# A change to a kernel

A Trainium2 kernel in raw Bass. Each change is traced through the code before it is run; then its result is given, and at the end why.

## The inputs

From the reference program:

~~~python
D_MODEL = 1024
BATCH = 1
SEQ = 256
DEPTH = 2
CHUNK = 64
Q_BLOCK = 128
NORM_EPS = 1e-6
DA_HEADS = 4
DA_DK = 64
DA_DV = 2 * DA_DK
HG_HEADS = 4
HG_DK = 128
HG_DV = 128
ML_HEADS = 4
ML_DK = 128
ML_DV = 128
ML_CONV = 4
N_BRANCH = 3
BRANCH_W = 512
D_FF = 2816
N_EXPERTS = 8
TOP_K = 2
N_DENSE = (DEPTH + 1) // 2
N_MOE = DEPTH // 2
A_QK = DA_HEADS * DA_DK
COLS = (('a_q1', A_QK), ('a_q2', A_QK), ('a_k1', A_QK), ('a_k2', A_QK),
        ('a_v', DA_HEADS * DA_DV),
        ('b_q', HG_HEADS * HG_DK), ('b_f', HG_HEADS * HG_DK),
        ('b_i', HG_HEADS * HG_DV), ('b_g', HG_HEADS * HG_DV),
        ('c_qk', 2 * ML_HEADS * ML_DK), ('c_v', ML_HEADS * ML_DV),
        ('c_o', ML_HEADS * ML_DV), ('c_i', ML_HEADS), ('c_f', ML_HEADS),
        ('gate', N_BRANCH * D_MODEL))
COL_NAMES = tuple(n for n, _ in COLS)
COL_OFFSETS = tuple(int(v) for v in np.cumsum([s for _, s in COLS])[:-1])
D_IN = sum(s for _, s in COLS)
HEAD_DIM = 64
BLOCK = 128
def setup_inputs(seed=0):
    out = dict(first_inputs(seed))
    for name, value in second_inputs(seed + 1).items():
        if name != "x":
            out[name + "_2"] = value
    return out
def setup_inputs(seed=0):
    import zlib
    import numpy as np
    out = dict(_drawn_inputs(seed))
    spreads = {}
    factors = {'norm1_w': 4.677,
     'norm2_w': 2.999,
     'c_conv_b': 6.889,
     'a_qnorm_w': 8.0,
     'a_knorm_w': 7.431,
     'a_lambda_q1': 4.753,
     'a_lambda_k1': 4.701,
     'a_lambda_q2': 5.926,
     'a_lambda_k2': 5.13,
     'a_subln_w': 8.0,
     'b_lb_logits': 3.675,
     'b_gnorm_w': 8.0,
     'c_igate_b': 64.0,
     'c_norm_w': 8.0,
     'moe_router_b': 6.972,
     'norm_g_2': 8.0,
     'fox_q_norm_2': 8.0,
     'fox_k_norm_2': 8.0,
     'dsw_q_norm_2': 8.0,
     'dsw_k_norm_2': 8.0}
    for name, (base, spread) in spreads.items():
        noise = np.random.default_rng([zlib.crc32(name.encode()), seed]).standard_normal(out[name].shape)
        drawn = base * np.exp(spread * noise) if base else spread * noise
        out[name] = __import__('jax').numpy.asarray(drawn.astype(out[name].dtype))
    for name, factor in factors.items():
        out[name] = (out[name] * factor).astype(out[name].dtype)
    return out
~~~

## The kernel

This version passes the check below. Parts that the changes do not touch are left out, as marked.

~~~python
import math
from contextlib import ExitStack, contextmanager
import numpy as np
import concourse.bass as bass
from concourse import mybir
F32 = mybir.dt.float32
I32 = mybir.dt.int32
ACT = mybir.ActivationFunctionType
ALU = mybir.AluOpType
X = mybir.AxisListType.X
P = 128
D = 1024
KC = D // P
T = 2
S = T * P
DEPTH = 2
UNIT = 2048
UC = UNIT // KC
RING = 11
RING_MIX = 7
D_FF = 2816
FG = D_FF // UC
NE = 8
EXPERT_UNITS = 3 * FG
EPS = 1e-6
NEG = -1e30
HEADS = 4
# ... lines 28 to 31 left out
QUADS = 4
# ... lines 33 to 47 left out
for _name, _n in [("c", KC), ("bmod", 2 * 48), ("n1", 2 * KC), ("n2", 2 * KC), ("router", KC * NE),
# ... lines 49 to 51 left out
    COLS[_name] = (sum(n for _, n in COLS.values()), _n)
N_COLS = sum(n for _, n in COLS.values())
ROWS = {}
# ... lines 55 to 69 stand in the diff
    after = [("fox", 0, j) for j in range(4 * QUADS)] + [("foxo", 0, j) for j in range(4)]
    after += [("dsw", 0, j) for j in range((3 * DG + 1) * QUADS)] + [("dswo", 0, j) for j in range(4)]
    return before, experts, after
def ring_plan():
# ... lines 74 to 88 stand in the diff
    def __init__(self, sem):
        self.sem, self.n, self.turn = sem, 0, 0
    def more(self, n=1):
        self.n += n
        return self.sem, self.n + self.turn
    def at(self, n):
        return self.sem, n + self.turn
@contextmanager
def turns(eng, times, per):
    with eng.Fori(0, times) as i:
# ... lines 99 to 102 left out
        for c, n in per.items():
            assert c.n - start[c] == n, (c.sem, c.n - start[c], n)
            c.turn, c.n = 0, start[c] + n * times
# ... lines 106 to 111 stand in the diff
            return ctx.enter_context(nc.sbuf_tensor(name, list(shape), dt))
        def sem(name):
            return ctx.enter_context(nc.semaphore(name))
        ring = sb("ring", P, RING, UNIT)
        W = ring[:, RING_MIX:RING, :].rearrange("p a b -> p (a b)")
        x = sb("x_rows", P, T, D)
        hT = sb("hT", P, KC, S)
        RW = 2560
        RA = sb("RA", P, T, RW)
        RB = sb("RB", P, T, RW)
        YT = sb("YT", P, 3, HEADS, S)
        QT2 = sb("QT2", P, 3072)
        gates_row = sb("gates_row", P, 2, D)
        colt = sb("colt", P, N_COLS)
        rowt = sb("rowt", P, N_ROWS)
        ident = sb("ident", P, P)
        ones = sb("ones", P, P)
        tri = sb("tri", P, P)
        causal = sb("causal", P, S)
        causalT = sb("causalT", P, P)
        dist = sb("dist", P, S)
        lev = sb("lev", P, len(LEVELS), P)
# ... lines 134 to 147 stand in the diff
        sinr = sb("sinr", P, T, ROT)
        posi = sb("posi", P, T, dt=I32)
        idx = sb("idx", P, S, dt=I32)
        idx2 = sb("idx2", P, S, dt=I32)
        iotaf = sb("iotaf", P, P)
        most = sb("most", P, 1, dt=I32)
        negS = small[:, 192:200]
        sumS = small[:, 200:208]
        recS = small[:, 208:216]
# ... lines 157 to 162 stand in the diff
            return colt[:, o:o + n]
        def row(name):
            o, n = ROWS[name]
            return rowt[:, o:o + n]
        landed = [sem(f"landed{s}") for s in range(RING)]
        unit_done = sem("unit_done")
        burst_for_dve = sem("burst_for_dve")
        burst_for_act = sem("burst_for_act")
        dve_took = sem("dve_took")
        act_took = sem("act_took")
        dve_gave_pe = sem("dve_gave_pe")
        act_gave_pe = sem("act_gave_pe")
        dve_gave_act = sem("dve_gave_act")
        act_gave_dve = sem("act_gave_dve")
        dve_step = sem("dve_step")
# ... lines 178 to 188 stand in the diff
        stages = ["mix0", "ffn0", "mix1", "moe", "fox", "dsw"]
        last = stages.index(stop) if stop else len(stages) - 1
        gain = {unit_done: EXPERT_UNITS, burst_for_act: FG + 1, burst_for_dve: 4,
                act_took: 2 * FG + 1, dve_took: FG + 5, dve_gave_pe: 2, dve_step: 12}
        full = {}
        def bank_of(eng, key, turn=None):
            bank, s, v = full[key]
            eng.wait_ge(s, v if turn is None else turn * gain[s] + v)
            return bank
        A_QT = W[:, 0:2048].rearrange("p (b s) -> p b s", b=8)
        A_SQ = W[:, 2048:3072]
        COND = W[:, 3072:4096].rearrange("p (k n) -> p k n", k=KC)
# ... lines 201 to 230 left out
        moe_sum = RB[:, :, 1024:2048]
# ... lines 232 to 241 left out
        ATT = [(t, h) for t in range(T) for h in range(4)]
        block = ctx.enter_context(nc.Block())
        @block.tensor
        def _(pe):
# ... lines 246 to 248 left out
            from_dve, from_act = Count(dve_gave_pe), Count(act_gave_pe)
            freed = {}
            state = {"unit": 0, "U": 0, "T": 0, "S": 0}
            def free(bank):
                if bank in freed:
                    c, n = freed[bank]
                    pe.wait_ge(*c.at(n))
# ... lines 256 to 261 left out
            def need(key):
                who, n = ticket[key]
                pe.wait_ge(*took[who].at(n))
            def next_bank(kind):
                banks = {"U": [0, 1], "T": [2, 3], "S": [4, 6]}[kind]
                b = banks[state[kind] % 2]
                state[kind] += 1
                free(b)
                if kind == "S":
                    free(b + 1)
                return b
            def landed_unit(turn=None, base_fill=None):
                u = state["unit"]
                state["unit"] += 1
                s, fill, _ = plan[u]
                if turn is None:
                    pe.wait_ge(landed[s], 16 * fill)
# ... lines 279 to 284 stand in the diff
                b = next_bank("U")
                for t in range(tiles):
                    for k in range(KC):
                        m = pe.matmul(ps[:, b, t * UC:(t + 1) * UC], lhs[:, k, t * P:(t + 1) * P],
                                      ring[:, s, k * UC:(k + 1) * UC], start=k == 0, stop=k == KC - 1)
                m.then_inc(unit_done, 1)
                unit_full(who, [b], key)
# ... lines 292 to 295 left out
            def finish(m, who, banks, key):
                c, sem_ = (for_dve, burst_for_dve) if who == "dve" else (for_act, burst_for_act)
                c.more()
                m.then_inc(sem_, 1)
                full[key] = (banks[0], sem_, c.n)
                taken_by(who, banks, key)
# ... lines 302 to 306 left out
            def norm_T(tag, src):
                for t in range(T):
                    pe.wait_ge(*from_dve.more())
                    for g in range(2):
# ... lines 311 to 316 stand in the diff
                    b = next_bank("U")
                    for k in range(KC):
                        m = pe.matmul(ps[:, b, 0:UC], COND[:, k, :], ring[:, s, k * UC:(k + 1) * UC],
                                      start=k == 0, stop=k == KC - 1)
                    m.then_inc(unit_done, 1)
                    unit_full("dve", [b], ("mod", l, j))
            def diff_attention(l):
                QT = A_QT
                for t in range(T):
                    pe.wait_ge(*from_dve.more())
# ... lines 327 to 330 left out
                for t in range(T):
                    nk = (t + 1) * P
                    def score(h):
# ... lines 334 to 339 left out
                        finish(m, "dve", [b], ("aS", l, t, h))
                    score(0)
                    bo = 5 + 2 * t
# ... lines 343 to 350 stand in the diff
                        need(("aA", l, t, h))
                        if h == 0:
# ... lines 353 to 358 left out
            def y_T(l, br):
                for t in range(T):
                    pe.wait_ge(*from_dve.more())
                    transposes("dve", ("yT", l, br, t), [(Y_A, Y_B, Y_C)[br][:, t, i, :] for i in range(4)])
            def hgrn(l):
                Qb, Kb, Qp, Kp, att, attx = B_Q, B_K, B_QP, B_KP, B_ATT, B_ATTX
                for i in range(2):
                    for t in range(T):
# ... lines 367 to 377 stand in the diff
                    for t in range(T):
                        b = next_bank("S")
                        for h in range(HEADS):
# ... lines 381 to 384 left out
                pe.wait_ge(*from_dve.more())
# ... lines 386 to 411 left out
            def mlstm(l):
# ... lines 413 to 433 left out
                for h in range(HEADS):
                    b = next_bank("S")
                    pe.matmul(ps[:, b, 0:S], QK[:, 4 + h, 0:P], QK[:, h, :], start=True, stop=True)
                    m = pe.matmul(ps[:, b, S:S + P], QK[:, 4 + h, P:S], QK[:, h, P:S], start=True, stop=True)
                    finish(m, "dve", [b, b + 1], ("cw", l, h))
                    gates(l, range(min(6 + h, C_UNITS), min(7 + h, C_UNITS)))
                    need(("cw", l, h))
                    Wt = C_W
                    vv = lambda t_: RA[:, t_, 1024 + h * CV:1024 + (h + 1) * CV]
                    b = next_bank("T")
# ... lines 444 to 447 left out
            def merge(l, br):
                need(("yT", l, br, T - 1))
                for j in range(2):
# ... lines 451 to 456 left out
                    m.then_inc(unit_done, 1)
                    unit_full("dve", [b, b + 1], ("branch", l, br, j))
            def project(tag, src_ready):
                for t in range(T):
                    pe.wait_ge(*from_dve.more())
                    for g in range(2):
                        transposes("act", (tag, t, g), [src_ready(t, 4 * g + i) for i in range(4)])
                need((tag, T - 1, 1))
# ... lines 465 to 479 stand in the diff
                y_T(l, 1)
                mlstm(l)
                merge(l, 0)
                gates(l, range(8, 12))
# ... lines 484 to 489 stand in the diff
                for g in range(2):
                    b = next_bank("T")
# ... lines 492 to 507 left out
            def swiglu(l, turn=None):
                tiles = T if turn is None else 1
                def down(g):
# ... lines 511 to 520 left out
                    m.then_inc(unit_done, 1)
# ... lines 522 to 527 left out
                for g in range(FG):
# ... lines 529 to 532 left out
                    if turn is not None and g == 2:
                        pe.wait_ge(*from_dve.more())
                        transposes("act", ("spread", l), [pick_w[:, t, :] for t in range(T)])
                    if turn is not None and g == FG - 1:
# ... lines 537 to 542 stand in the diff
                    taken_by("dve", [4 + 2 * t, 5 + 2 * t], ("y", l, t))
                if turn is not None:
                    scatter(l)
            def ffn(l):
# ... lines 547 to 556 left out
                pe.wait_ge(*from_dve.more())
# ... lines 558 to 567 left out
                pe.wait_ge(unit_done, done.n)
                pe.wait_ge(most_known, 1)
                more = pe.value_load(most[0:1, 0:1], min_val=0, max_val=S)
                before = {c: c.n for c in (done, for_act, for_dve)}
                with pe.If(more > P):
                    experts(2)
                with pe.Else():
                    for c, n in before.items():
                        pe.sem_inc(c.sem, c.n - n)
            def all_taken():
                for c in took.values():
                    pe.wait_ge(c.sem, c.n)
                freed.clear()
            def experts(l):
# ... lines 582 to 587 left out
                with turns(pe, NE, {c: gain[c.sem] for c in
# ... lines 589 to 630 left out
            def fox():
# ... lines 632 to 640 left out
                pe.wait_ge(*from_dve.more())
# ... lines 642 to 647 left out
                def turn_rows(qd):
                    QA = F_QA
                    pe.wait_ge(*from_dve.more())
# ... lines 651 to 662 left out
            def dsw():
# ... lines 664 to 666 left out
                def turn_rows(qd):
                    rows = (RA, RB)[qd % 2]
                    pe.wait_ge(*from_dve.more())
# ... lines 670 to 695 left out
            state["end"] = state["unit"]
            ticket["units"] = state["unit"]
        @block.sync
# ... lines 699 to 706 stand in the diff
            units = ticket["units"]
            def kind(u):
                return 0 if u is None else 2 if u >= n_before else 1
# ... lines 710 to 717 stand in the diff
            while u < min(units, n_before):
                load(u)
                u += 1
            def expert_loads(base):
                for k in range(RING):
                    load(base + k, n_before + k)
# ... lines 724 to 730 stand in the diff
                for k in range((NE - 1) * EXPERT_UNITS + RING, n_experts):
                    load(base + k, n_before + k)
            if units > n_before:
                expert_loads(n_before)
                for s in range(RING):
                    sp.wait_ge(landed[s], 16 * max(f for s_, f, _ in plan[:n_before + n_experts] if s_ == s))
                sp.wait_ge(most_known, 1)
# ... lines 738 to 740 left out
                with sp.Else():
                    for s in range(RING):
                        sp.sem_inc(landed[s], 16 * (n_experts // RING))
                for u in range(n_before + 2 * n_experts, units):
                    load(u, u - n_experts)
            for t in range(T):
                sp.wait_ge(out_ready, 1)
                sp.dma_start(out_d[t * P:(t + 1) * P, :], x[:, t, :]).then_inc(out_written, 16)
            sp.wait_ge(out_written, 16 * T)
        @block.gpsimd
        def _(pool):
            n = [0]
            def link(ins):
                n[0] += 1
                ins.then_inc(pool_step, 1)
                pool.wait_ge(pool_step, n[0])
            link(pool.memset(ones[:, :], 1.0))
            link(pool.memset(ident[:, :], 0.0))
            link(pool.affine_select(out=ident[:, :], in_=ident[:, :], compare_op=ALU.not_equal, fill=1.0,
                                    base=0, pattern=[[-1, P]], channel_multiplier=1))
            link(pool.affine_select(out=tri[:, :], in_=ones[:, :], compare_op=ALU.is_ge, fill=0.0,
                                    base=0, pattern=[[1, P]], channel_multiplier=-1))
            link(pool.memset(causal[:, :], 0.0))
            link(pool.affine_select(out=causal[:, P:S], in_=causal[:, P:S], compare_op=ALU.is_ge, fill=NEG,
                                    base=0, pattern=[[-1, P]], channel_multiplier=1))
            link(pool.memset(causalT[:, :], 0.0))
            link(pool.affine_select(out=causalT[:, :], in_=causalT[:, :], compare_op=ALU.is_ge, fill=NEG,
                                    base=0, pattern=[[1, P]], channel_multiplier=-1))
            link(pool.memset(sel[:, :, :], 0.0))
            link(pool.affine_select(out=sel[:, :, :], in_=sel[:, :, :], compare_op=ALU.not_equal, fill=1.0,
                                    base=0, pattern=[[-1, HEADS], [0, P]], channel_multiplier=1))
# ... lines 772 to 774 left out
            link(pool.affine_select(out=dist[:, P:S], in_=dist[:, P:S], compare_op=ALU.is_ge, fill=0.0,
                                    base=0, pattern=[[-1, P]], channel_multiplier=1))
            link(pool.affine_select(out=dmask[:, 0, 0:P], in_=dmask[:, 0, 0:P], compare_op=ALU.is_ge, fill=0.0,
                                    base=0, pattern=[[1, P]], channel_multiplier=-1))
            link(pool.tensor_tensor(dist[:, P:S], dist[:, P:S], dmask[:, 0, 0:P], ALU.add))
            link(pool.affine_select(out=dist[:, P + 64:S], in_=dist[:, P + 64:S], compare_op=ALU.is_ge,
                                    fill=-NEG, base=-64, pattern=[[0, 64]], channel_multiplier=1))
# ... lines 782 to 791 left out
            pool.memset(junk[:, :], 0.0).then_inc(masks_made, 1)
        @block.scalar
        def _(act):
            step, took = Count(act_step), Count(act_took)
            gave_pe, gave_dve = Count(act_gave_pe), Count(act_gave_dve)
            from_dve = Count(dve_gave_act)
            def link(ins, c=step):
                ins.then_inc(c.sem, 1)
                act.wait_ge(*c.more())
            def fn(out, in_, func, **kw):
                return nc.scalar.activation(out, in_, func, **kw)
            def taken(key):
                who, n = ticket[key]
                act.wait_ge({"dve": dve_took, "act": act_took}[who], n)
            def rows_out(key, dst, func=ACT.Copy, turn=None):
                b = bank_of(act, key, turn)
                tiles = dst.shape[1]
                link(fn(dst, ps[:, b, 0:tiles * UC].rearrange("p (t c) -> p t c", t=tiles), func), took)
# ... lines 810 to 812 left out
            def root(a):
                act.wait_ge(*from_dve.more())
                link(fn(a, a, ACT.Sqrt), gave_dve)
            def norm_T(first=False):
                if not first:
                    act.wait_ge(*from_dve.more())
                for t in range(T):
                    link(fn(RB[:, t, 0:D], x[:, t, :], ACT.Square, accum_out=ssx[:, t:t + 1]), gave_dve)
                root(ssx)
# ... lines 822 to 828 left out
            def constants():
                act.wait_ge(*from_dve.more())
                link(fn(lamt[:, 0:4], small[:, 0:4], ACT.Exp), gave_dve)
                act.wait_ge(*from_dve.more())
                link(fn(lbc[:, 2, :], lbc[:, 3, :], ACT.Sigmoid, scale=-1.0))
                softplus_of_minus_abs(lbc[:, 4, :], lbc[:, 3, :], gave_dve)
                act.wait_ge(*from_dve.more())
                link(fn(sinr[:, :, :], sinr[:, :, :], ACT.Sin))
                link(fn(cosr[:, :, :], cosr[:, :, :], ACT.Sin), gave_dve)
            def diff_attention(l):
                root(meansq[:, 0:32])
                for t in range(T):
                    nk = (t + 1) * P
                    for h in range(HEADS):
                        act.wait_ge(*from_dve.more())
                        link(fn(A_E[:, 0:nk], A_S[:, 0:nk], ACT.Exp, bias=negS[:, 0:1],
# ... lines 845 to 850 stand in the diff
                if j < 4:
                    rows_out(("c", l, j), RA[:, :, j * UC:(j + 1) * UC])
# ... lines 853 to 864 left out
            def hgrn(l):
# ... lines 866 to 870 left out
                if l > 0:
                    act.wait_ge(*from_dve.more())
# ... lines 873 to 875 left out
                for i in range(len(LEVELS)):
                    act.wait_ge(*from_dve.more())
# ... lines 878 to 883 left out
                act.wait_ge(*from_dve.more())
# ... lines 885 to 892 left out
            def mlstm(l):
# ... lines 894 to 899 left out
                act.wait_ge(*from_dve.more())
                link(fn(C_EM4, C_EM4, ACT.Exp, scale=-1.0), gave_pe)
                act.wait_ge(*from_dve.more())
                link(fn(C_QK, C_QK, ACT.Silu), gave_pe)
                for h in range(HEADS):
                    act.wait_ge(*from_dve.more())
# ... lines 906 to 917 left out
            def mixer(l):
                norm_T(first=l == 0)
                for j in range(6):
# ... lines 921 to 929 stand in the diff
                project(f"m{l}")
            def swiglu(l, turn=None):
                tiles = T if turn is None else 1
# ... lines 933 to 936 left out
                    rows_out(("w1", l, g), gate_h[:, g % 2, 0:tiles * UC].rearrange("p (t c) -> p t c", t=tiles),
                             ACT.Silu, turn)
# ... lines 939 to 943 left out
            def ffn(l):
# ... lines 945 to 948 left out
                act.wait_ge(*from_dve.more())
                link(fn(comb[:, :, :], comb[:, :, :], ACT.Exp), gave_dve)
                def experts(l):
# ... lines 952 to 956 left out
                before = took.n
                with act.If(more > P):
                    experts(2)
                with act.Else():
                    act.sem_inc(act_took, took.n - before)
# ... lines 962 to 966 left out
            def attention(groups, tag, qd, name, units, turned):
                def exps(n):
                    t, _ = ATT[n]
                    act.wait_ge(*from_dve.more())
# ... lines 971 to 1015 left out
            mixer(0)
# ... lines 1017 to 1025 stand in the diff
            if want("fox"):
                fox()
            if want("dsw"):
                dsw()
        @block.vector
        def _(dve):
# ... lines 1032 to 1037 stand in the diff
                dve.wait_ge(*c.more())
            def taken(key, turn=None):
                _, n = ticket[key]
                dve.wait_ge(act_took, n if turn is None else turn * gain[act_took] + n)
            def tt(out, a, b, op, c=step):
                link(v.tensor_tensor(out, a, b, op), c)
            def ts(out, a, s1, s2, op0, op1=None, c=step):
                if op1 is None:
                    link(v.tensor_scalar(out, a, s1, None, op0), c)
                else:
                    link(v.tensor_scalar(out, a, s1, s2, op0, op1), c)
            def stt(out, a, s_, b, op0, op1, c=step):
                link(v.scalar_tensor_tensor(out, a, s_, b, op0, op1), c)
# ... lines 1051 to 1063 left out
            def norm_T(tag, scale, shift, between=None):
                for t in range(T):
                    dve.wait_ge(*from_act.more())
                inverse_root(ssx, D)
                for t in range(T):
                    ts(RB[:, t, 0:D], x[:, t, :], ssx[:, t:t + 1], None, ALU.mult, c=gave_pe)
                if between:
                    between()
                for t in range(T):
                    for g in range(2):
                        b = bank_of(dve, (tag, t, g))
                        for i in range(4):
                            k = 4 * g + i
                            o, src = hT[:, k, t * P:(t + 1) * P], ps[:, b, i * P:(i + 1) * P]
                            c = took if i == 3 else step
                            if shift is None:
                                ts(o, src, scale[:, k:k + 1], None, ALU.mult, c=c)
                            else:
                                ts(o, src, scale[:, k:k + 1], shift[:, k:k + 1], ALU.mult, ALU.add, c=c)
            def constants():
# ... lines 1084 to 1124 left out
                ts(w, cosr[:, :, :], math.pi, -two_pi, ALU.is_gt, ALU.mult)
                tt(cosr[:, :, :], cosr[:, :, :], w, ALU.add)
                ts(cosr[:, :, :], cosr[:, :, :], 3.1415925, -3.1415925, ALU.min, ALU.max)
# ... lines 1128 to 1148 stand in the diff
                for t in range(T):
                    square_sums(meansq[:, 4 * t:4 * t + 4], Y[:, t, :, :].rearrange("p h d -> p (h d)"),
                                sq[:, 0:512], HEADS, HD)
# ... lines 1152 to 1162 left out
            def diff_attention(l):
# ... lines 1164 to 1177 left out
                for t in range(T):
                    nk = (t + 1) * P
                    for h in range(HEADS):
# ... lines 1181 to 1186 left out
                        link(v.reciprocal(recS[:, 0:2], sumS[:, 0:2]))
                        tt(recS[:, 1:2], recS[:, 1:2], lamt[:, 4 + l:5 + l], ALU.mult)
# ... lines 1189 to 1201 stand in the diff
                if l > 0:
                    for h in range(HEADS):
                        ts(B_QP[:, h, :], B_E[:, h, :], lbc[:, 3, h:h + 1], None, ALU.subtract)
# ... lines 1205 to 1248 left out
            def mlstm(l):
# ... lines 1250 to 1275 left out
                for h in range(HEADS):
                    stt(C_G[:, 0:P], C_M[:, h, 0:P], -1.0, causalT[:, :], ALU.mult, ALU.add)
# ... lines 1278 to 1283 stand in the diff
                    o = ps[:, b, :].rearrange("p (t c) -> p t c", t=T)
                    den = small[:, 272:274]
# ... lines 1286 to 1311 left out
            def add_rows(tag, gate=None):
                tmp = RB[:, :, 2048:2304]
                for j in range(4):
                    b = bank_of(dve, (tag, j))
                    if gate is None:
                        link(v.tensor_copy(tmp, view(b, T, UC)), took)
                    else:
                        g = gate[:, j * UC:(j + 1) * UC].unsqueeze(1).broadcast_to([P, T, UC])
                        tt(tmp, view(b, T, UC), g, ALU.mult, c=took)
                    o = x[:, :, j * UC:(j + 1) * UC]
                    tt(o, o, tmp, ALU.add, c=gave_act if j == 3 else step)
            def mixer(l):
# ... lines 1324 to 1336 stand in the diff
                hgrn(l)
                mlstm(l)
                merge(l, 0)
                y_T(l, 2, col("cnorm", l))
# ... lines 1341 to 1347 stand in the diff
                    taken(("w1", l, g), turn)
                    b = bank_of(dve, ("w3", l, g), turn)
                    tt(hid[:, g % 2, 0:tiles, :], view(b, tiles, UC),
# ... lines 1351 to 1356 stand in the diff
                       c=gave_pe if t else step)
            def picked(l, name, turn=None):
                for g in range(2):
# ... lines 1360 to 1367 stand in the diff
                link(v.tensor_copy(w9[:, :, 0:NE], w_all))
                link(v.memset(w9[:, :, NE:NE + 1], 0.0))
                picks(0)
                picked(l, "pick0")
                with turns(dve, NE, {c: gain[c.sem] for c in (took, step, gave_pe)}) as i:
# ... lines 1373 to 1383 left out
                    for t in range(T):
                        b = bank_of(dve, ("back", l, t), i)
# ... lines 1386 to 1400 stand in the diff
                lg = ps[:, b, 0:T * NE].rearrange("p (t e) -> p t e", t=T)
                tt(comb[:, :, :], lg, row("rb").unsqueeze(1).broadcast_to([P, T, NE]), ALU.add, c=took)
# ... lines 1403 to 1431 left out
                before = {c: c.n for c in (took, step, gave_pe)}
                with dve.If(more > P):
                    experts(2)
                with dve.Else():
# ... lines 1436 to 1442 stand in the diff
                dve.wait_ge(*from_act.more())
                def score(n):
# ... lines 1445 to 1563 left out
            v.memset(junk[:, 0:1], 0.0).then_inc(out_ready, 1)
# ... lines 1565 to 1569 left out
def lay_out(inp):
    before, experts, after = stream_plan()
# ... lines 1572 to 1574 left out
    starts = {n: [c for lo, hi in spans for c in range(lo, hi, UC)]
              for n, spans in (("a", W_IN_A), ("b", W_IN_B), ("c", W_IN_C))}
# ... lines 1577 to 1583 stand in the diff
        elif name == "gate":
            stream[u] = unit_of(w_in[l], W_IN_GATE + j * UC)
        elif name == "branch":
# ... lines 1587 to 1602 left out
    def put(name, a, lo=0):
# ... lines 1604 to 1642 left out
~~~

## The check

Each version is built for the chip and then run in the instruction-level simulator with its race detector on. The run must end, and the outputs must be finite and agree with the reference within bounds. A version can fail by a data race, a semaphore race, a deadlock, NaN or inf, wrong values, a read of memory that it has not written, or a refusal by the build. The simulator fills memory that was never written with NaN and refuses most reads of bytes that still belong to an earlier tile.

## Change 1, to the kernel above

~~~diff
--- before.py
+++ after.py
@@ -55,15 +55,22 @@
 for _name, _n in [("lam", 2 * 4 * AK), ("rb", NE), ("foxbf", 16), ("dswg", 2 * DG * 64)]:
     ROWS[_name] = (sum(n for _, n in ROWS.values()), _n)
 N_ROWS = sum(n for _, n in ROWS.values())
+FFN_PARTS = [([(0, j) for j in range(20, 24)] + [(1, j) for j in range(24)])[(3 * g + 1) * (g > 0):3 * g + 4]
+             for g in range(FG - 1)]
 def stream_plan():
     def mixer(l):
-        parts = [("mod", 0, 8), ("a", 0, 6), ("b", 0, 8), ("mod", 8, 24), ("c", 0, 8), ("gate", 0, 8),
-                 ("branch", 0, 2), ("gate", 8, 12), ("branch", 2, 6), ("out", 0, 4)]
-        return [(name, l, j) for name, lo, hi in parts for j in range(lo, hi)]
+        first = [("mod", l, j) for j in range(8)] if l == 0 else []
+        pairs = [(name, l, j + o) for j in range(8) for name, o in (("b", 0), ("part", 8))[:2 - l]]
+        late = [("part", l, j) for j in range(16, 20)] if l == 0 else []
+        parts = [("gate", 0, 8), ("branch", 0, 2), ("gate", 8, 12), ("branch", 2, 6), ("out", 0, 4)]
+        return (first + [("a", l, j) for j in range(6)] + pairs + [("c", l, j) for j in range(8)] + late
+                + [(name, l, j) for name, lo, hi in parts for j in range(lo, hi)])
     def ffn(name, e):
         u = [("w1" + name, e, 0), ("w3" + name, e, 0)]
         for g in range(1, FG):
             u += [("w1" + name, e, g), ("w3" + name, e, g), ("w2" + name, e, g - 1)]
+            if name == "f":
+                u += [("part", *p) for p in FFN_PARTS[g - 1]]
         return u + [("w2" + name, e, FG - 1)]
     before = mixer(0) + ffn("f", 0) + mixer(1)
     experts = [u for e in range(NE) for u in ffn("m", e)]
@@ -74,15 +81,18 @@
     before, experts, after = stream_plan()
     experts = experts * 2
     fills, last, out = [0] * RING, [None] * RING, []
-    at = 0
-    for name, _, _ in before + experts + after:
-        n = RING if name[:2] in ("w1", "w2", "w3") else RING_MIX
+    at, freed = 0, {"part": 0, "": 0}
+    for name, l, j in before + experts + after:
+        in_ffn = name[:2] in ("w1", "w2", "w3") or (name == "part" and (l == 1 or j >= 20))
+        n = RING if in_ffn else RING_MIX
         if out and n != kind:
             at = 0
         kind, s = n, at % n
         fills[s] += 1
         out.append((s, fills[s], last[s]))
-        last[s] = len(out) - 1
+        who = name if name in freed else ""
+        freed[who] += 1
+        last[s] = (len(out) - 1, who, freed[who])
         at += 1
     return out
 class Count:
@@ -106,6 +116,12 @@
 def two_blocks(nc, stream, cols_d, rows_d, bgate_d, x_d, pos_d, out_d, stop=None):
     n_before, n_experts, n_after = (len(u) for u in stream_plan())
     plan = ring_plan()
+    names = stream_plan()[0]
+    part_units = {(l, j): u for u, (name, l, j) in enumerate(names) if name == "part"}
+    n_parts = len(part_units)
+    parts_order = list(dict.fromkeys((l, j // 4) for l, j in part_units))
+    parts_at = {p: n for n, p in enumerate(parts_order)}
+    parts_by = {g: [(l, j // 4) for l, j in (FFN_PARTS[g - 2] if g >= 2 else []) if j % 4 == 3] for g in range(FG)}
     ctx = ExitStack()
     with ctx:
         def sb(name, *shape, dt=F32):
@@ -134,14 +150,15 @@
         dmask = sb("dmask", P, DG, S)
         sel = sb("sel", HEADS, HEADS, P)
         cond = sb("cond", P, KC)
-        modc = sb("modc", P, 48)
-        A1 = sb("A1", P, KC)
-        A2 = sb("A2", P, KC)
+        modc_l = [sb(f"modc{l}", P, 48) for l in range(DEPTH)]
+        A1_l = [sb(f"A1{l}", P, KC) for l in range(DEPTH)]
+        A2_l = [sb(f"A2{l}", P, KC) for l in range(DEPTH)]
         junk = sb("junk", P, P)
         small = sb("small", P, 512)
         lamt = sb("lamt", P, 8)
         lbc = sb("lbc", P, 6, HEADS)
         qc66 = sb("qc66", P, 2)
+        part_sum = sb("part_sum", P, 4 * UC)
         aT_sb = sb("aT_sb", P, 2, P)
         comb = sb("comb", P, T, NE)
         cosr = sb("cosr", P, T, ROT)
@@ -157,6 +174,8 @@
         meansq = small[:, 128:176]
         ssx = small[:, 448:450]
         ps = ctx.enter_context(nc.psum_tensor("ps", [P, 8, 512], F32))
+        PART = [part_sum[:, :], QT2[:, 2048:3072]]
+        gates_l = [gates_row[:, :, :], QT2[:, 0:2048].rearrange("p (a b) -> p a b", a=2)]
         psS = [ps[:, 4:6, :].rearrange("p a b -> p (a b)"), ps[:, 6:8, :].rearrange("p a b -> p (a b)")]
         def col(name, lo=0, n=1):
             o = COLS[name][0] + lo
@@ -178,11 +197,11 @@
         act_step = sem("act_step")
         pool_step = sem("pool_step")
         most_known = sem("most_known")
+        part_done = sem("part_done")
         masks_made = sem("masks_made")
         inputs_in = sem("inputs_in")
         bgate_in = sem("bgate_in")
         work_free = sem("work_free")
-        gates_free = sem("gates_free")
         out_ready = sem("out_ready")
         out_written = sem("out_written")
         ticket = {}
@@ -279,6 +298,8 @@
                 else:
                     pe.wait_ge(landed[s], turn * (16 * 3) + 16 * fill)
                 return s
+            def skip_unit():
+                state["unit"] += 1
             def rows_unit(who, key, turn=None, tiles=T, lhs=None):
                 lhs = hT if lhs is None else lhs
                 s = landed_unit(turn)
@@ -311,6 +332,21 @@
                         transposes("dve", (tag, t, g),
                                    [src[:, t, (4 * g + i) * P:(4 * g + i + 1) * P] for i in range(4)])
                 need((tag, T - 1, 1))
+            def mod_spread(l, part):
+                pe.wait_ge(part_done, 4 * parts_at[l, part] + 4)
+                acc = PART[parts_at[l, part] % 2]
+                if part in (2, 5):
+                    for i in range(2):
+                        b = next_bank("T")
+                        m = pe.matmul(ps[:, b, :], ones[:, :], acc[:, 512 * i:512 * (i + 1)],
+                                      start=True, stop=True)
+                        finish(m, "dve", [b], ("modp", l, part, i))
+                else:
+                    b = next_bank("T")
+                    for i in range(8):
+                        m = pe.matmul(ps[:, b, i:i + 1], acc[:, i * P:(i + 1) * P], ones[:, 0:1],
+                                      start=True, stop=True)
+                    finish(m, "dve", [b], ("modp", l, part, 0))
             def mod(l, units):
                 for j in units:
                     s = landed_unit()
@@ -343,8 +379,12 @@
                     for h in range(HEADS):
                         if h + 1 < HEADS:
                             score(h + 1)
-                        n = 8 + 2 * (HEADS * t + h)
-                        mod(l, range(n, n + 2))
+                        n = HEADS * t + h
+                        rows_unit("act", ("b", l, n))
+                        if l == 0:
+                            skip_unit()
+                        if l == 0 and n == 5:
+                            mod_spread(0, 2)
                         pe.wait_ge(*from_dve.more())
                         a = A_W[:, h % 2, :]
                         transposes("act", ("aA", l, t, h), [a[:, i * P:(i + 1) * P] for i in range(t + 1)])
@@ -367,11 +407,16 @@
                         transposes("act", ("bT", l, i, t),
                                    [RB[:, t, 512 * i + j * P:512 * i + (j + 1) * P] for j in range(4)])
                 y_T(l, 0)
+                if l == 0:
+                    mod_spread(0, 3)
                 rows_unit("act", ("c", l, 0))
                 for n in range(len(LEVELS) + 1):
                     if n + 1 < C_UNITS:
                         rows_unit("act", ("c", l, n + 1))
                     else:
+                        if l == 0:
+                            for _ in range(4):
+                                skip_unit()
                         gates(l, range(0, 1))
                     pe.wait_ge(*from_dve.more())
                     q, k = (Qb, Kb) if n == 0 else (Qp, Kp)
@@ -465,15 +510,13 @@
                 for j in range(4):
                     rows_unit("dve", (tag + "o", j))
             def mixer(l):
-                pe.wait_ge(*from_dve.more())
-                mod(l, range(8))
                 if l == 0:
+                    pe.wait_ge(*from_dve.more())
+                    mod(l, range(8))
                     pe.wait_ge(masks_made, 1)
                 norm_T(f"n1{l}", RB)
                 for j in range(6):
                     rows_unit("act", ("a", l, j))
-                for j in range(8):
-                    rows_unit("act", ("b", l, j))
                 diff_attention(l)
                 hgrn(l)
                 gates(l, range(2, 3))
@@ -484,6 +527,8 @@
                 y_T(l, 2)
                 merge(l, 1)
                 merge(l, 2)
+                if l == 0:
+                    mod_spread(0, 4)
                 project(f"m{l}", lambda t, i: RA[:, t, i * P:(i + 1) * P])
             def gather(l, first):
                 pe.wait_ge(*from_dve.more())
@@ -537,6 +582,11 @@
                         gather(l, False)
                     if g >= 1:
                         down(g - 1)
+                    if turn is None and g >= 1:
+                        for _ in FFN_PARTS[g - 1]:
+                            skip_unit()
+                        for part in parts_by[g]:
+                            mod_spread(*part)
                 turn_rows(FG - 1)
                 down(FG - 1)
                 for t in range(tiles):
@@ -699,8 +749,9 @@
         def _(sp):
             sp.dma_start(colt[:, :], cols_d).then_inc(inputs_in, 16)
             sp.dma_start(rowt[:, :], rows_d.broadcast_to([P, N_ROWS])).then_inc(inputs_in, 16)
-            sp.dma_start(gates_row[:, :, :].rearrange("p a b -> p (a b)"),
-                         bgate_d[0:1, :].broadcast_to([P, 2 * D])).then_inc(bgate_in, 16)
+            for l in range(DEPTH):
+                sp.dma_start(gates_l[l].rearrange("p a b -> p (a b)"),
+                             bgate_d[l:l + 1, :].broadcast_to([P, 2 * D])).then_inc(bgate_in, 16)
             sp.dma_start(posi[:, :], pos_d).then_inc(inputs_in, 16)
             for t in range(T):
                 sp.dma_start(x[:, t, :], x_d[t * P:(t + 1) * P, :]).then_inc(inputs_in, 16)
@@ -710,8 +761,8 @@
             def load(u, at=None):
                 s, _, prev = plan[u]
                 if prev is not None:
-                    sp.wait_ge(unit_done, prev + 1)
-                if s >= RING_MIX and kind(u) != kind(prev):
+                    sp.wait_ge(part_done if prev[1] else unit_done, prev[2])
+                if s >= RING_MIX and kind(u) != kind(prev and prev[0]):
                     sp.wait_ge(work_free, kind(u))
                 sp.dma_start(ring[:, s, :], stream[u if at is None else at, :, :]).then_inc(landed[s], 16)
             u = 0
@@ -724,7 +775,7 @@
                 with sp.Fori(0, NE - 1) as i:
                     for k in range(EXPERT_UNITS):
                         s = plan[base + RING + k][0]
-                        sp.wait_ge(unit_done, i * EXPERT_UNITS + (base + k + 1))
+                        sp.wait_ge(unit_done, i * EXPERT_UNITS + (base - n_parts + k + 1))
                         sp.dma_start(ring[:, s, :],
                                      stream[bass.ds(i * EXPERT_UNITS + (n_before + RING + k), 1), :, :]
                                      .squeeze(0)).then_inc(landed[s], 16)
@@ -845,6 +896,9 @@
                                 accum_out=sumS[:, 0:1]))
                         link(fn(A_E[:, nk:2 * nk], A_S[:, nk:2 * nk], ACT.Exp, bias=negS[:, 1:2],
                                 accum_out=sumS[:, 1:2]), gave_dve)
+                        n = HEADS * t + h
+                        rows_out(("b", l, n), RB[:, :, n * UC:(n + 1) * UC],
+                                 ACT.Silu if n in (2, 3, 6, 7) else ACT.Copy)
                         blocks_out(("aA", l, t, h), aT_sb[:, 0:t + 1, :], t + 1)
                 root(meansq[:, 0:8])
             def c_rows(l, j):
@@ -921,9 +975,6 @@
                     if l == 0 and j == 2:
                         constants()
                     rows_out(("a", l, j), RA[:, :, j * UC:(j + 1) * UC])
-                for j in range(8):
-                    rows_out(("b", l, j), RB[:, :, j * UC:(j + 1) * UC],
-                             ACT.Silu if j in (2, 3, 6, 7) else ACT.Copy)
                 diff_attention(l)
                 hgrn(l)
                 mlstm(l)
@@ -1017,9 +1068,6 @@
             if want("ffn0"):
                 ffn(0)
             if want("mix1"):
-                act.wait_ge(gates_free, 1)
-                act.dma_start(gates_row[:, :, :].rearrange("p a b -> p (a b)"),
-                              bgate_d[1:2, :].broadcast_to([P, 2 * D])).then_inc(bgate_in, 16)
                 mixer(1)
             if want("moe"):
                 ffn(1)
@@ -1032,6 +1080,7 @@
             step, took = Count(dve_step), Count(dve_took)
             gave_pe, gave_act = Count(dve_gave_pe), Count(dve_gave_act)
             from_act = Count(act_gave_dve)
+            part = Count(part_done)
             v = nc.vector
             def link(ins, c=step):
                 ins.then_inc(c.sem, 1)
@@ -1128,21 +1177,40 @@
                 ts(sinr[:, :, :], sinr[:, :, :], 3.1415925, -3.1415925, ALU.min, ALU.max, c=gave_act)
                 dve.wait_ge(*from_act.more())
             def mod(l, units):
+                modc = modc_l[l]
                 for j in units:
                     b = bank_of(dve, ("mod", l, j))
-                    part = j // 4
-                    if part in (2, 5):
-                        if j == 8:
-                            dve.wait_ge(bgate_in, 16 * (l + 1))
-                        o = gates_row[:, part // 3, (j % 4) * UC:(j % 4 + 1) * UC]
-                        tt(o, ps[:, b, 0:UC], o, ALU.add, c=took)
+                    for i in range(2):
+                        k = 2 * j + i
+                        link(v.scalar_tensor_tensor(junk[:, :], ps[:, b, i * P:(i + 1) * P], 1.0, ident[:, :],
+                                                    ALU.mult, ALU.mult, accum_out=modc[:, k:k + 1]),
+                             took if i else step)
+            def mod_part(l, j):
+                n = parts_at[l, j // 4]
+                if j % 4 == 0 and n >= 2:
+                    of = parts_order[n - 2]
+                    bank_of(dve, ("modp", *of, int(of[1] in (2, 5))))
+                s, fill, _ = plan[part_units[l, j]]
+                dve.wait_ge(landed[s], 16 * fill)
+                acc = PART[n % 2][:, (j % 4) * UC:(j % 4 + 1) * UC]
+                for k in range(KC):
+                    w = ring[:, s, k * UC:(k + 1) * UC]
+                    if k == 0:
+                        ts(acc, w, cond[:, 0:1], None, ALU.mult)
                     else:
-                        for i in range(2):
-                            k = 2 * j + i
-                            link(v.scalar_tensor_tensor(junk[:, :], ps[:, b, i * P:(i + 1) * P], 1.0, ident[:, :],
-                                                        ALU.mult, ALU.mult, accum_out=modc[:, k:k + 1]),
-                                 took if i else step)
+                        stt(acc, w, cond[:, k:k + 1], acc, ALU.mult, ALU.add, c=part if k == KC - 1 else step)
+            def mod_spread(l, p):
+                if p in (2, 5):
+                    dve.wait_ge(bgate_in, 16 * DEPTH)
+                    for i in range(2):
+                        b = bank_of(dve, ("modp", l, p, i))
+                        g = gates_l[l][:, p // 3, 512 * i:512 * (i + 1)]
+                        tt(g, ps[:, b, :], g, ALU.add, c=took)
+                else:
+                    b = bank_of(dve, ("modp", l, p, 0))
+                    link(v.tensor_copy(modc_l[l][:, 8 * p:8 * p + 8], ps[:, b, 0:8]), took)
             def mod_bias(l, lo, A, norm):
+                modc = modc_l[l]
                 tt(modc[:, lo:lo + 16], modc[:, lo:lo + 16], col("bmod", l * 48 + lo, 16), ALU.add)
                 stt(A[:, :], modc[:, lo + 8:lo + 16], 1.0, col(norm, l * KC, KC), ALU.add, ALU.mult)
             def head_norm(Y, sq, gate=None):
@@ -1189,13 +1257,17 @@
                         a = A_W[:, h % 2, 0:nk]
                         ts(a, A_E[:, 0:nk], recS[:, 0:1], None, ALU.mult)
                         stt(a, A_E[:, nk:2 * nk], recS[:, 1:2], a, ALU.mult, ALU.add, c=gave_pe)
-                        n = 8 + 2 * (HEADS * t + h)
-                        mod(l, range(n, n + 2))
+                        if l == 0:
+                            n = HEADS * t + h
+                            mod_part(0, 8 + n)
+                            if n == 5:
+                                mod_spread(0, 2)
                     b = bank_of(dve, ("aO", l, t))
                     link(v.tensor_copy(Y_A[:, t, :, :], view(b, HEADS)), took)
                 head_norm(Y_A, A_SQ)
-                mod_bias(l, 24, A2, "n2")
                 y_T(l, 0, col("subln", l), 1.0 - lam_init)
+                if l == 0:
+                    mod_spread(0, 3)
             def hgrn(l):
                 dve.wait_ge(*from_act.more())
                 stt(B_E, B_B, 0.0, B_E, ALU.min, ALU.subtract)
@@ -1278,6 +1350,8 @@
                     ts(C_G[:, P:S], C_M[:, h, P:S], -1.0, None, ALU.mult)
                     stt(C_G[:, S:S + P], C_M[:, h, P:S], -1.0, causalT[:, :], ALU.mult, ALU.add, c=gave_act)
                     dve.wait_ge(*from_act.more())
+                    if l == 0:
+                        mod_part(0, 16 + h)
                     b = bank_of(dve, ("cw", l, h))
                     stt(C_W, ps[:, b, 0:384], HD ** -0.5, C_E, ALU.mult, ALU.mult, c=took)
                     b = bank_of(dve, ("cO", l, h))
@@ -1324,13 +1398,13 @@
                 if l == 0:
                     dve.wait_ge(inputs_in, 16 * 5)
                     dve.wait_ge(*from_act.more())
-                link(v.tensor_copy(COND, cond[:, :].unsqueeze(2).broadcast_to([P, KC, P])), gave_pe)
+                    link(v.tensor_copy(COND, cond[:, :].unsqueeze(2).broadcast_to([P, KC, P])), gave_pe)
                 def first_mod():
                     if l == 0:
                         dve.wait_ge(masks_made, 1)
-                    mod(l, range(8))
-                    mod_bias(l, 0, A1, "n1")
-                norm_T(f"n1{l}", A1, modc[:, 0:8], first_mod)
+                        mod(l, range(8))
+                    mod_bias(l, 0, A1_l[l], "n1")
+                norm_T(f"n1{l}", A1_l[l], modc_l[l][:, 0:8], first_mod)
                 if l == 0:
                     constants()
                 diff_attention(l)
@@ -1341,7 +1415,10 @@
                 merge(l, 1)
                 merge(l, 2)
                 v.memset(junk[:, 0:1], 0.0).then_inc(work_free, 1)
-                add_rows(f"m{l}o", gates_row[:, 0, :])
+                if l == 0:
+                    mod_spread(0, 4)
+                mod_bias(l, 24, A2_l[l], "n2")
+                add_rows(f"m{l}o", gates_l[l][:, 0, :])
             def hidden(l, turn=None):
                 tiles = T if turn is None else 1
                 for g in range(FG):
@@ -1351,6 +1428,11 @@
                        gate_h[:, g % 2, 0:tiles * UC].rearrange("p (t c) -> p t c", t=tiles), ALU.mult, c=took)
                     if turn is not None and g == FG - 3:
                         picks(1)
+                    if turn is None and g >= 1:
+                        for p in FFN_PARTS[g - 1]:
+                            mod_part(*p)
+                        for p in parts_by[g]:
+                            mod_spread(*p)
             def picks(e):
                 for t in range(T):
                     ts(pick[:, t, :], iotaf[:, :], pos9[:, t, e:e + 1], None, ALU.is_equal,
@@ -1360,8 +1442,8 @@
                     b = bank_of(dve, (name, l, g), turn)
                     for i in range(4):
                         k = 4 * g + i
-                        ts(hT[:, k, 0:P], ps[:, b, i * P:(i + 1) * P], A2[:, k:k + 1], modc[:, 24 + k:25 + k],
-                           ALU.mult, ALU.add, c=took if i == 3 else step)
+                        ts(hT[:, k, 0:P], ps[:, b, i * P:(i + 1) * P], A2_l[1][:, k:k + 1],
+                           modc_l[1][:, 24 + k:25 + k], ALU.mult, ALU.add, c=took if i == 3 else step)
             def experts(l):
                 ts(pos9[:, :, 0:NE], pos_all, -float(P * (l - 1)), None, ALU.add)
                 link(v.memset(pos9[:, :, NE:NE + 1], -1.0))
@@ -1386,15 +1468,13 @@
                         tt(moe_sum[:, t, :], ps[:, b:b + 2, :].rearrange("p a b -> p (a b)"), moe_sum[:, t, :],
                            ALU.add, c=took)
             def ffn(l):
-                norm_T(f"n2{l}", A2, modc[:, 24:32])
+                norm_T(f"n2{l}", A2_l[l], modc_l[l][:, 24:32])
                 if l == 0:
                     hidden(l)
                     bank_of(dve, ("y", l))
                     for t in range(T):
                         y = ps[:, 4 + 2 * t:6 + 2 * t, :].rearrange("p a b -> p (a b)")
-                        tt(RB[:, t, 0:D], y, gates_row[:, 1, :], ALU.mult, c=took)
-                        if t == T - 1:
-                            v.memset(junk[:, 0:1], 0.0).then_inc(gates_free, 1)
+                        tt(RB[:, t, 0:D], y, gates_l[0][:, 1, :], ALU.mult, c=took)
                         tt(x[:, t, :], x[:, t, :], RB[:, t, 0:D], ALU.add, c=gave_act if t else step)
                     return
                 b = bank_of(dve, "router")
@@ -1436,7 +1516,7 @@
                     for c, n in before.items():
                         dve.sem_inc(c.sem, c.n - n)
                 for t in range(T):
-                    tt(RB[:, t, 0:D], moe_sum[:, t, :], gates_row[:, 1, :], ALU.mult)
+                    tt(RB[:, t, 0:D], moe_sum[:, t, :], gates_l[1][:, 1, :], ALU.mult)
                     tt(x[:, t, :], x[:, t, :], RB[:, t, 0:D], ALU.add, c=gave_act if t else step)
             def attention(groups, tag, mask, scale, qd, norm_rows, turned):
                 rows, gate_at = (RA, RB)[qd % 2], 3 * groups * UC
@@ -1577,7 +1657,7 @@
     ffns = {"f": [inp[n] for n in ("ffn_w1", "ffn_w3", "ffn_w2")],
             "m": [inp[n][0] for n in ("moe_w1", "moe_w3", "moe_w2")]}
     for u, (name, l, j) in enumerate(units):
-        if name == "mod":
+        if name in ("mod", "part"):
             stream[u] = unit_of(w_mod[l], j * UC)
         elif name in starts:
             stream[u] = unit_of(w_in[l], starts[name][j])
~~~

### Trace

1. Inventory, in diff order.
- `FFN_PARTS` and `stream_plan`: "part" units are paired with b, put late after c (j 16..19), and added to ffn "f".
- `ring_plan`: the previous occupant becomes `(index, who, count)`.
- Setup: `part_units`, `parts_at`, `parts_by`.
- SBUF: per-layer `modc_l`, `A1_l`, `A2_l`; new `part_sum`; `PART` and `gates_l` alias `QT2`. Semaphore `part_done` is added and `gates_free` removed.
- PE: `skip_unit`, `mod_spread`; b rows move into `diff_attention`; skips in `hgrn`, `mixer`, `swiglu`.
- SP: two bgate DMAs; `load` waits on `part_done` or `unit_done`; the expert offset loses `n_parts`.
- ACT: b `rows_out` moves; the bgate DMA goes.
- DVE: `mod_part`, `mod_spread`, `mod_bias` move; `mod_part(0, 16 + h)` enters `mlstm`; `COND` is copied for layer 0 only.
- Host: "part" is laid out as "mod".

2. `FFN_PARTS`. FG = 11, so there are 10 entries. g=0 takes list items 0..3, which are (0,20..23). g=1 takes 4..6, which are (1,0..2). g=8 takes 25..27, which are (1,21..23). g=9 is empty. All 28 are covered, and index g-1 never exceeds 9. `parts_by` gives (0,5) at g=2, (1,0) at 4, (1,1) at 5, (1,2) at 6, (1,3) at 8, (1,4) at 9, (1,5) at 10. Each spread follows its fourth part by one group.

3. Arithmetic of the new path. `acc` on partition p holds the sum over k of `cond[:, k]` times the weights. `ones` as the stationary operand sums over partitions and broadcasts, 512 fp32 columns, exactly one bank. The other form writes 8 one-column results; `first_mm` clears bits, not data, by the Trainium skill's PSUM page, so earlier columns survive. Column 8p+i equals the old k = 2j+i. The values agree.

4. bgate: two DMAs give 32, and DVE waits `16 * DEPTH` = 32. No partial count is used. Whether hidden views put mixer or MoE scratch into `QT2` is in left-out lines; nothing printed does.

5. Take order at n=5 of `diff_attention`. PE issues aS(1,2) and then two modp bursts, whereas DVE takes modp, modp, aS(1,2). Could a ticket be met early or never? Call the tickets m, m+1, m+2. aA(1,1) needs a T bank at m+1, which the second modp take reaches. aA(1,2) needs m+2, reached by the aS(1,2) take that precedes its own `from_dve` wait. The S bank of aS(1,2) is next used after that same wait. No hang and no unordered reuse here.

6. b rows: ACT stores b(n) and then aA(n), as PE issues them. PE needs aA(1,3) before `hgrn`, so all eight b rows have landed. `hT` is still intact.

7. Ring indices of mixer(0), with 7 slots: mod 0..7, a 8..13, pairs (b_j, part 8+j) 14..29, c 30..37, late parts 16..19 at 38..41, gates 0..7 at 42..49. The slot is index mod 7, so each occupant's predecessor is index-7.

8. Pairs: b4 is index 22 and its predecessor is 15, part 8, freed by DVE at n=0. Part 11 is index 21 with predecessor 14, b0. Both are freed in earlier iterations, so this stretch flows. The c units 30..37 have predecessors 23..30, also freed in time. Parts 16..19 have predecessors 31..34, that is c1..c4, used in `hgrn`.

9. Gates: gate 0 (42) waits for c5, gate 1 for c6, gate 2 for c7. Gate 3 (45) follows 38, part 16. Gate 4 (46) follows part 17, gate 5 (47) follows part 18, gate 6 (48) follows 41, part 19. `load` executes `sp.wait_ge(part_done if prev[1] else unit_done, prev[2])`. Eight parts came before, so the waits are `part_done` 9, 10, 11 and 12 for gates 3, 4, 5 and 6.

10. Who makes part 19? Only DVE in `mlstm`, through `mod_part(0, 16 + h)` at h=3. Part 16 comes at h=0, part 17 at h=1, part 18 at h=2. Each stands just before `bank_of(dve, ("cw", l, h))`, which is followed by `bank_of(dve, ("cO", l, h))`.

11. When does PE need gate 6? In its head loop at h=0: `finish(m, "dve", [b, b + 1], ("cw", l, h))`, then `gates(l, range(min(6 + h, C_UNITS), min(7 + h, C_UNITS)))`, with 8 units giving range(6, 7). Only afterwards come `need(("cw", l, h))` and the cO matmuls. The body of `gates` is left out. Yet gates are stream units, and `landed_unit` hands them out by the sequential `state["unit"]`, so gate j must consume unit 42+j, waiting on its landing.

12. By hand: DVE at h=0 does part 16 (`part_done` 9), takes cw0 if PE issued it, then waits for cO0. PE at h=0, if it arrives, waits for gate 6 to land. SP can load gate 3 at 9, but gate 4 needs 10, which is part 17 at DVE h=1, beyond cO0. So SP stops at gate 4. PE never gets gate 4, 5 or 6, and cO0 is never issued. The cycle is SP on `part_done`, DVE on the PE burst, PE on `landed`.

13. Could the cycle open through hidden lines? Gates 3..5 fall in left-out `mlstm` lines before the loop, since `gates(l, range(2, 3))` stands ahead of `mlstm` and gate 6 stands in it. That only makes PE stop earlier, before cw0. SP issues in program order, so no later load passes. The four `skip_unit` calls in `hgrn` only move PE's index and free nothing. The slots beyond 6 are not used here, because part j<20 of layer 0 gets `RING_MIX`.

14. Remaining places. The ffn parts: (1,8) at DVE g=4 waits for modp (1,0), which PE issues at g=4 from parts finished at g=3; no cycle. The expert wait `base - n_parts + k + 1` with 40 parts matches the non-part count. Space: growth is 4352 bytes, and N_COLS, ROT and DG are not printed, so the total cannot be formed.

15. Weighing: the ring cycle in layer 0's `mlstm` holds on every schedule, since all three queues run in order and nothing else increments `part_done`. It is met before any output exists. The `QT2` alias and the space total remain only possible faults. The forecast is a hang, with SP waiting for `part_done` 10 or, if PE stops before the loop's inputs, 9.

Verdict before the run: it deadlocks (chance of passing: 5 in 100).

### Result

The version deadlocked.

~~~text
DeadlockException: Deadlock detected!
simulate(): machine quiescent with 7 timeline(s) still parked — deadlock:
  Core 0: PE waits for SP, SP waits for DVE, DVE waits for PE.
  The program has branches, so an instruction said to be still to come may never run.
  Core 0: PE is stuck at I-923 (EventSemaphore, just before kernel.py:309): landed3 (Sem103) is 96 and must be >= 112. SP I-6741 (DMACopy, kernel.py:767) would add 16, but SP is stuck at it; 36 more instructions would add to it.
  Core 0: SP is stuck at I-6741 (DMACopy, kernel.py:767): part_done (Sem124) is 8 and must be >= 9. DVE I-10801 (TensorScalarPtr, kernel.py:1099) would add 1, but comes 17 instructions after I-10770, where DVE is stuck; 31 more instructions would add to it.
  Core 0: DVE is stuck at I-10770 (TensorCopy, kernel.py:1344): burst_for_dve (Sem112) is 45 and must be >= 46. PE I-981 (Matmult, kernel.py:469) would add 1, but comes 55 instructions after I-923, where PE is stuck; 255 more instructions would add to it.
  Core 0: ACT is stuck at I-8335 (Activation, kernel.py:853): unit_done (Sem111) is 33 and must be >= 34. PE I-939 (Matmult, kernel.py:309) would add 1, but comes 16 instructions after I-923, where PE is stuck; 226 more instructions would add to it.
  Core 0: PL is stuck at I-14202 (EventSemaphore, just after kernel.py:843): barrier_Pool_Activation_PE_DVE_SP_gather (Sem96) is 0 and must be >= 4. SP I-14199 (Drain, just after kernel.py:799) would add 1, but comes 490 instructions after I-6741, where SP is stuck; 3 more instructions would add to it.
~~~

## Trying a fix

Steps 9 and 13: PE waits for landed3 at 112, the seventh fill of slot 3 (unit 45, gate 3); SP needs part_done 9; DVE is stuck at burst_for_dve 46, before part 16. Parts 16 to 19 must finish on DVE before mlstm; units 38 to 41 need only c1 to c4.

~~~diff
--- before.py
+++ after.py
@@ -1351,6 +1351,4 @@
                     stt(C_G[:, S:S + P], C_M[:, h, P:S], -1.0, causalT[:, :], ALU.mult, ALU.add, c=gave_act)
                     dve.wait_ge(*from_act.more())
-                    if l == 0:
-                        mod_part(0, 16 + h)
                     b = bank_of(dve, ("cw", l, h))
                     stt(C_W, ps[:, b, 0:384], HD ** -0.5, C_E, ALU.mult, ALU.mult, c=took)
@@ -1410,4 +1408,7 @@
                 diff_attention(l)
                 hgrn(l)
+                if l == 0:
+                    for j in range(16, 20):
+                        mod_part(0, j)
                 mlstm(l)
                 merge(l, 0)
~~~

Units 38 to 41 wait only for c1 to c4, which PE uses in hgrn, so DVE raises part_done to 12 before it waits on any mlstm burst, and SP can load gates 3 to 6. Counts and their order stay the same, and the build already allocated the memory. The ffn parts show no cycle when followed group by group. What remains is that QT2 may be used by a left-out view, or that a later fault was hidden. Chance of passing: 83 in 100.

The patched version passed the check.

The run confirms that taking parts 16 to 19 before `mlstm` breaks the cycle; the patched version was not run on a chip. The patch cures the fault and keeps the change, but gives up interleaving these parts with the head loop. "Parts 16 to 19 must finish on DVE before mlstm" is too strong: a point inside `mlstm`, ahead of the wait for the first burst that follows gate 3, or a later place for `late` in `stream_plan` with PE's four `skip_unit` calls moved to match, would by the code also serve.

## Why change 1 failed

The code decides the case: loads issue in stream order, and a slot is reloaded only once its reader is finished. Before the change every unit in this stretch was released by PE itself through `unit_done`, in the order in which PE used the units, so the loads of gates 3 to 6 did not depend on DVE's place in `mlstm`. The waits are semaphore waits in the program itself, so a chip would hang too (not run).

The trace in hindsight. The forecast was right. Step 9 decided it. Step 12 is false in "DVE at h=0 does part 16 (`part_done` 9)" and in "So SP stops at gate 4": DVE stops 17 instructions before the ninth increment, and SP stops at gate 3. Step 13 placed gates 3..5 in left-out `mlstm` lines; I-923, ahead of the burst at I-981, bears out that PE stops before cw0. Step 15 kept 10 and 9 open; the result settles 9. Step 1 is false in listing a skip in `mixer`: the diff puts the `skip_unit` calls in `diff_attention`, `hgrn` and `swiglu`, and `mixer` gains only a `mod_spread`; the forecast does not rest on it. The `QT2` alias and the space total were doubts only; the patched version keeps both and passes.

To carry over. When units freed by another engine are inserted into a shared ring, compute each later unit's slot predecessor. Check that its reader can finish without anything that the matmul engine issues only after its wait for the unit that replaces it.
